# Transformer layer: banded attention, spatial gating, convolutional feed-forward block

A Trainium2 kernel in Tile, and a series of changes to it. Each change is traced through the code, then its result is given.

The kernel normalises and modulates 1152 tokens, runs a gated spatial branch and banded attention with cached sample keys, then the output projection and a gated feed-forward block with a short convolution. Most large matmuls use operands split into a high and a low part, three matmuls per pair, accumulated in PSUM; `product` forms the feed-forward products over blocks, and sums and differences of blocks, held in `opnd[0]` and `opnd[1]`. Large SBUF tiles share 14 slots of tag `s`, the weights loaded by `load_w` pass through 5 staging slots `wst` into 9 slots `wp`, and PSUM is divided into `mm` and `tp` tiles, with one `s` tile besides until `psum_phase(6, 2, 0)`. Tile orders data and slots with semaphores, while `tc.manual_schedule` fixes the code order on TensorE, ScalarE and VectorE from the output projection to the end of `f == 0`. Python generators such as `between()`, `block_pair_1()` and `down_steps()` are advanced in small steps to interleave that work.

## The inputs

The reference program's inputs, by name, type and shape:

~~~text
x_prompt: float32 [1, 1024, 1024]
x_sample: float32 [8, 16, 1024]
cache_attn_k: float32 [1, 8, 128, 8, 64]
cache_attn_v: float32 [1, 8, 128, 8, 64]
cache_ffn_conv: float32 [1, 8, 2, 2816]
c_prompt: float32 [1, 1024]
c_sample: float32 [8, 1024]
norm1_g: float32 [1, 1024]
norm2_g: float32 [1, 1024]
w_ada: float32 [1, 1024, 6144]
b_ada: float32 [1, 6144]
w_in: float32 [1, 1024, 4608]
q_norm_g: float32 [1, 64]
k_norm_g: float32 [1, 64]
rel_bias: float32 [1, 8, 257]
v_norm_g: float32 [1, 512]
w_spatial: float32 [1, 4, 128, 128]
b_spatial: float32 [1, 4, 128]
w_out_a: float32 [1, 512, 1024]
w_out_b: float32 [1, 512, 1024]
w_out: float32 [1, 1024, 1024]
w_ffn_in: float32 [1, 1024, 5632]
ffn_conv_w: float32 [1, 3, 2816]
ffn_conv_b: float32 [1, 2816]
w_ffn_out: float32 [1, 2816, 1024]
~~~

## The kernel

This version passes the check below. Parts that the changes do not touch are left out, as marked.

~~~python
from contextlib import ExitStack
from itertools import zip_longest
import concourse.bass as bass
import concourse.tile as tile
from concourse import mybir
from concourse._compat import with_exitstack
from concourse.masks import make_identity
F32 = mybir.dt.float32
F32R = mybir.dt.float32r
AF = mybir.ActivationFunctionType
ALU = mybir.AluOpType
AX = mybir.AxisListType
P = 128
D = 1024
KD = D // P
SEQ = 1024
NTP = SEQ // P
NT = NTP + 1
TOK = NT * P
CH = 384
NC = TOK // CH
QB = TOK // 4
DB, DS = 8, 16
H, DH = 8, 64
DA = H * DH
NPAIR = H // 2
NREL = 257
BAND = 640
DFF = 2816
NF = DFF // P
EPS = 1e-6
NEG = -1.0e30
@with_exitstack
def tile_layer(ctx: ExitStack, tc: tile.TileContext, io):
# ... lines 35 to 37 left out
    const = ctx.enter_context(tc.tile_pool(name="const", bufs=1))
    xp = ctx.enter_context(tc.tile_pool(name="xp", bufs=1))
    wp = ctx.enter_context(tc.tile_pool(name="wp", bufs=9))
    wst = ctx.enter_context(tc.tile_pool(name="wst", bufs=5))
    slot = ctx.enter_context(tc.tile_pool(name="slot", bufs=14))
    psums = ctx.enter_context(ExitStack())
    banks = {}
    def psum_phase(mm, tp, s):
        psums.close()
        pl = psums.enter_context(tc.tile_pool(name=f"psum{mm}{tp}{s}", bufs=1, space=bass.MemoryType.PSUM))
        banks.update(pool=pl, mm=mm, tp=tp, s=s)
    psum_phase(3, 3, 1)
    dram = ctx.enter_context(tc.tile_pool(name="dram", bufs=1, space=bass.MemoryType.DRAM))
    def dap(t, off, ap):
        return bass.AP(tensor=t.tensor, offset=t.offset + off, ap=ap)
    def stile(n, name, dt=F32):
        t = slot.tile([P, 1152], dt, tag="s", name=name)
        return t[:, :n]
    def mmps(name, n=512):
        return banks["pool"].tile([P, 512], F32, tag="mm", name=name, bufs=banks["mm"])[:, :n]
    def tpps(name, n=512):
        return banks["pool"].tile([P, 512], F32, tag="tp", name=name, bufs=banks["tp"])[:, :n]
    def sps2(name):
        return banks["pool"].tile([P, 2, 512], F32, tag="s", name=name, bufs=banks["s"])
    def split(hi, lo, src, eng=None):
        act.activation(hi, src, AF.Copy)
        (eng or dve).tensor_tensor(lo, src, hi.bitcast(F32), ALU.subtract)
    def load_w(src, shape, name, eng=None):
        n = 1
        for s in shape:
            n *= s
        st = wst.tile([P, 512], F32, tag="wst", name=f"{name}s")
        dst = st[:, :n]
        if len(shape) == 2:
            dst = dst.rearrange("p (a b) -> p a b", a=shape[0])
        if len(shape) == 3:
            dst = dst.rearrange("p (c a b) -> p c a b", c=shape[0], a=shape[1])
            for i in range(shape[0]):
                sp.dma_start(dst[:, i], src[:, i])
        else:
            sp.dma_start(dst, src)
        w = wp.tile([P, 2, 512], F32R, tag="w", name=name)
        split(w[:, 0, :n], w[:, 1, :n], st[:, :n], eng)
        return w
    def mm3(ps, pairs):
        n = len(pairs)
        for i, (ah, al, bh, bl) in enumerate(pairs):
            pe.matmul(ps, lhsT=ah, rhs=bh, start=(i == 0), stop=False)
            pe.matmul(ps, lhsT=ah, rhs=bl, start=False, stop=False)
            pe.matmul(ps, lhsT=al, rhs=bh, start=False, stop=(i == n - 1))
    def mm_tok(ps, xT, w, t, n):
        c, o = divmod(t * P, CH)
        hi, lo = xT[0][c], xT[1][c]
        mm3(ps, [(hi[:, k, o:o + P], lo[:, k, o:o + P], w[k][:, 0, :n], w[k][:, 1, :n]) for k in range(len(w))])
    def mm_feat(ps, xT, w, o, c):
        hi, lo = xT[0][c], xT[1][c]
        mm3(ps, [(w[k][:, 0, o:o + P], w[k][:, 1, o:o + P], hi[:, k, :], lo[:, k, :]) for k in range(len(w))])
    def new_xT(name):
        return [[xp.tile([P, KD, CH], F32R, tag=f"x{a}{c}", name=f"{name}{a}{c}") for c in range(NC)] for a in range(2)]
    ident = const.tile([P, P], F32, name="ident")
    make_identity(nc, ident)
    mhalf = const.tile([P, 4], F32, name="mhalf")
    pool.memset(mhalf, -0.5)
    def rstd_of(ss, n, width, pl, name):
        r = pl.tile([P, n], F32, tag=f"rs{n}", name=name, bufs=3)
        pool.tensor_scalar(r, ss, 1.0 / width, EPS, ALU.mult, ALU.add)
        pool.tensor_tensor(r, r, mhalf[:, 0:n], ALU.pow)
        return r
    NPAR = 2 * KD + KD + KD + 4 * NF + 1
    parT = const.tile([P, P], F32, name="parT")
    G2 = const.tile([P, KD, 9], F32, name="G2")
    S2 = const.tile([P, KD, 9], F32, name="S2")
    ada_d = dram.tile([3, P, 512], F32, name="ada_d")
    mb_d = dram.tile([KD, P, TOK], F32, name="mb_d")
    ga_d = dram.tile([KD, P, TOK], F32, name="ga_d")
    x1_d = dram.tile([TOK, D], F32, name="x1_d")
    aT_d = [dram.tile([P, TOK], F32, name=f"aT_d{f}") for f in range(NF)]
    rel_d = dram.tile([H, 512], F32, name="rel_d")
    relx_d = dram.tile([H, P, 512], F32, name="relx_d")
    x_p = io["x_prompt"].rearrange("b s d -> (b s) d")
    x_s = io["x_sample"].rearrange("b s d -> (b s) d")
    def xrows(t):
        return x_p[t * P:(t + 1) * P, :] if t < NTP else x_s
    w_in = io["w_in"][0]
    w_ada = io["w_ada"][0]
    cond = ctx_h.enter_context(tc.tile_pool(name="cond", bufs=1))
    cT = cond.tile([P, KD, 32], F32, name="cT")
    bp = ctx_h.enter_context(tc.tile_pool(name="bp", bufs=1))
    G1 = bp.tile([P, KD, 9], F32, name="G1")
    S1 = bp.tile([P, KD, 9], F32, name="S1")
    craw = stile(D, "craw")
    parr = cond.tile([P, P], F32, name="parr")
# ... lines 130 to 132 left out
    def load_x(c):
        buf = xp.tile([P, 3, D], F32, tag=f"x{c}2", name=f"xin{c}") if c < 2 else None
        for t in range(3 * c, 3 * c + 3):
            xts[t] = stile(D, f"x{t}") if buf is None else buf[:, t - 3 * c, :]
            sp.dma_start(xts[t], xrows(t))
            little()
            yield
    small = []
    def little():
        if small:
            sp.dma_start(*small.pop(0))
    def feat_rows(t):
        return t.rearrange("o (f p) -> (o f) p", p=P)
# ... lines 146 to 153 left out
    def load_ada(q):
        for u in (0, 2, 1, 3):
            dst = stile(D, f"adaw0_{q}_{u}").rearrange("p (k n) -> p k n", k=4)
            c0 = (u // 2) * D + q * 256
            r0 = (u % 2) * 512
            sp.dma_start(dst, w_ada[r0:r0 + 512, c0:c0 + 256].rearrange("(k r) n -> r k n", k=4))
            little()
            ada_u[q, u] = dst
            yield
    def both(*gens):
        for _ in zip_longest(*gens):
            pass
    both(load_ada(0), load_x(0))
    def load_block(src, n0, n, name, nk=KD, eng=None):
        return [load_w(src[k * P:(k + 1) * P, n0:n0 + n], [n], f"{name}_{k}", eng) for k in range(nk)]
    def load_pairs(src, n0, name, nk=KD):
        w = []
        for k in range(0, nk, 2):
            t = load_w(src[k * P:(k + 2) * P, n0:n0 + 256].rearrange("(k r) n -> r k n", k=2), [2, 256], f"{name}_{k}")
            w += [t[:, :, 0:256], t[:, :, 256:512]]
        return w
# ... lines 175 to 178 left out
    for k in range(KD):
        pe.transpose(ps[:, k * 9:(k + 1) * 9], csil[0:9, k * P:(k + 1) * P], ident[0:9, 0:9])
    dve.tensor_copy(cT[:, :, 0:9], ps[:, 0:9 * KD].rearrange("p (k r) -> p k r", k=KD))
    def normalise(xt, pl, jk, nm):
        ss = pl.tile([P, 1], F32, tag="ss", name=f"{nm}ss", bufs=4)
        act.activation(jk, xt, AF.Square, accum_out=ss)
        r = rstd_of(ss, 1, D, pl, f"{nm}r")
        dve.tensor_scalar(xt, xt, r, None, ALU.mult)
    def transpose_k(c, k, xs, nm):
        ps = tpps(f"{nm}ps{c}_{k}", CH)
        for i in range(3):
            pe.transpose(ps[:, i * P:(i + 1) * P], xs[i][:, k * P:(k + 1) * P], ident)
        return ps
    def modulate(xT, c, k, x, G, S, pl, nm, tag="modt", bufs=3):
        npr = CH if c < NC - 1 else CH - P
        t = pl.tile([P, CH], F32, tag=tag, name=f"{nm}t{c}_{k}", bufs=bufs)
# ... lines 195 to 221 left out
    def ada_T(sb, g):
        pst = tpps(f"adat{g}")
        for b in range(4):
            pe.transpose(pst[:, b * P:(b + 1) * P], sb[:, b * P:(b + 1) * P], ident)
        return pst.rearrange("p (b j r) -> p j b r", b=4, j=4)
    def bc9(v):
        return v.unsqueeze(2).to_broadcast([P, KD, 9])
    h1T = new_xT("h1T")
    wv = []
    NE = 5
    vbps = [mmps(f"vbps{t}") for t in range(3)]
    jps = sps2("jps").rearrange("p a b -> p (a b)")
    def mm_tok_k(ps, xT, w, t, k, n):
        c, o = divmod(t * P, CH)
        ah, al = xT[0][c][:, k, o:o + P], xT[1][c][:, k, o:o + P]
        pe.matmul(ps, lhsT=ah, rhs=w[:, 0, :n], start=(k == 0), stop=False)
        pe.matmul(ps, lhsT=ah, rhs=w[:, 1, :n], start=False, stop=False)
        pe.matmul(ps, lhsT=al, rhs=w[:, 0, :n], start=False, stop=(k == KD - 1))
    def vb_early(q, c):
        for k in (2 * q, 2 * q + 1):
            for t in range(3 * c, min(3 * c + 3, NE)):
                mm_tok_k(vbps[t], h1T, wv[k], t, k, 512)
    def load_wv(q):
        for k in (2 * q, 2 * q + 1):
            wv.append(load_w(w_in[k * P:(k + 1) * P, 2048:2560], [512], f"wv_{k}", pool))
    def ada_mm(q):
        ps = tpps(f"adaps0_{q}", P)
        for k in range(KD):
            for j in range(4):
                pe.matmul(ps[32 * j:32 * j + 32, :], lhsT=cT[:, k, :], rhs=ada_u[q, 2 * (j // 2) + k // 4][:, k % 4, (j % 2) * P:(j % 2 + 1) * P], start=(k == 0), stop=(k == KD - 1))
        return ps
    def shift_scale(q, ps):
        sb = bp.tile([P, P], F32, tag="adasb", name=f"adasb0_{q}", bufs=2)
        dve.tensor_copy(sb, ps)
        pst = tpps(f"adat0_{q}", P)
        pe.transpose(pst, sb, ident)
        pv = pst.rearrange("p (j r) -> p j r", j=4)
        qs = slice(2 * q, 2 * q + 2)
        def per_feature(v):
            return v[:, qs].unsqueeze(2).to_broadcast([P, 2, 9])
        dve.tensor_tensor(G1[:, qs, :], pv[:, 2:4, 0:9], per_feature(adab[:, KD:]), ALU.add)
        dve.tensor_tensor(G1[:, qs, :], G1[:, qs, :], per_feature(n1g), ALU.mult)
        dve.tensor_tensor(S1[:, qs, :], pv[:, 0:2, 0:9], per_feature(adab[:, 0:KD]), ALU.add)
    def modulate_q(c, q):
        for k in (2 * q, 2 * q + 1):
            modulate(h1T, c, k, xk[c][k], G1, S1, bp, "h1")
    xk = []
    ps0 = ada_mm(0)
    ps = tpps("parps")
    pe.transpose(ps[:, 0:NPAR], parr[0:NPAR, :], ident[0:NPAR, 0:NPAR])
    dve.tensor_copy(parT[:, 0:NPAR], ps[:, 0:NPAR])
    adab = parT[:, 0:2 * KD]
    dve.tensor_scalar(adab[:, KD:], adab[:, KD:], 1.0, None, ALU.add)
    n1g = parT[:, 2 * KD:3 * KD]
    n2g = parT[:, 3 * KD:4 * KD]
    convw = parT[:, 4 * KD:4 * KD + 3 * NF].rearrange("p (j f) -> p j f", j=3)
    convb = parT[:, 4 * KD + 3 * NF:NPAR - 1]
    qgc = const.tile([P, 1], F32, name="qgc")
    dve.tensor_scalar(qgc, parT[:, NPAR - 1:NPAR], DH ** -0.5, None, ALU.mult)
# ... lines 281 to 307 left out
    def ada_rest():
        for g in (1, 2):
            ps = tpps(f"adaps{g}")
            for k in range(KD):
                st = [stile(D, f"adaw{g}_{k}_{hf}") for hf in range(2)]
# ... lines 313 to 334 left out
    if True:
        vg = bp.tile([P, 512], F32, name="vg")
        sp.dma_start(vg, dap(io["v_norm_g"], 0, [[0, P], [1, 512]]))
        bsp = bp.tile([P, 4, P], F32, name="bsp")
# ... lines 339 to 341 left out
        wsT = bp.tile([P, 4, P], F32, name="wsT")
        ps = tpps("wsps")
        for g in range(4):
            pe.transpose(ps[:, g * P:(g + 1) * P], wsr[:, g, :], ident)
        dve.tensor_copy(wsT, ps.rearrange("p (g t) -> p g t", g=4))
        pool.affine_select(wsT, wsT, pattern=[[0, 4], [1, P]], compare_op=ALU.is_ge, fill=0.0, base=0, channel_multiplier=-1)
        wss = bp.tile([P, 4, P], F32, name="wss")
        pool.memset(wss, 0.0)
# ... lines 350 to 352 left out
        def mix_tile(t, vn):
            ws = wsT if t < NTP else wss
            mp = tpps(f"mixps{t}")
            for g in range(4):
                pe.matmul(mp[:, g * P:(g + 1) * P], lhsT=vn[:, g * P:(g + 1) * P], rhs=ws[:, g, :], start=True, stop=True)
# ... lines 358 to 371 left out
        for t in range(NT):
# ... lines 373 to 377 left out
            gv = bp.tile([P, 512], F32, tag="gv", name=f"gv{t}", bufs=2)
            act.activation(gv, ps, AF.Gelu_apprx_tanh)
            vn = bp.tile([P, 512], F32, tag="vn", name=f"vn{t}", bufs=2)
            ss = bp.tile([P, 1], F32, tag="ss", name=f"vss{t}", bufs=4)
            act.activation(vn, gv, AF.Square, accum_out=ss)
            r = rstd_of(ss, 1, 512, bp, f"vr{t}")
            dve.scalar_tensor_tensor(vn, gv, r, vg, ALU.mult, ALU.mult)
            if t == NTP:
# ... lines 386 to 391 left out
        for g in range(4):
# ... lines 393 to 395 left out
            for c in range(NC):
                cs = slice(c * CH, (c + 1) * CH)
                ps = mmps(f"ubps{g}_{c}", CH)
                mm_feat(ps, h1T, wu, (g % 2) * P, c)
                u = bp.tile([P, 512], F32, tag="gv", name=f"u{g}_{c}", bufs=2)[:, :CH]
# ... lines 401 to 415 left out
        for blk in range(4):
# ... lines 417 to 428 left out
            for i in range(2):
                for c in range(NC):
                    cs = slice(c * CH, (c + 1) * CH)
                    ps = mmps(f"pbps{blk}_{i}_{c}", CH)
                    mm3(ps, [(wb[k][:, 0, i * P:(i + 1) * P], wb[k][:, 1, i * P:(i + 1) * P], obT[0][k][:, cs], obT[1][k][:, cs]) for k in range(4)])
                    dve.tensor_tensor(sgs[i][:, cs], ps, sgs[i][:, cs], ALU.mult)
                sp.dma_start(mb_d[2 * blk + i], sgs[i])
        for _ in ada_steps:
            pass
    ctx_h.close()
    oaT = []
    with tc.tile_pool(name="atp", bufs=1) as atp:
        kg = atp.tile([P, DH], F32, name="kg")
# ... lines 442 to 447 left out
        def out_rows(new, cached, t, c0, n):
            if t < NTP:
                return io[new].rearrange("o b s h d -> (o b s) (h d)")[(t - 4) * P:(t - 3) * P, c0:c0 + n]
            return io[cached].rearrange("o b s h d -> (o b s) (h d)")[:, c0:c0 + n]
# ... lines 452 to 469 left out
        def project_qk(p):
# ... lines 471 to 477 left out
            def finish(t, qk):
                tp = mmps(f"qkt{p}_{t}")
                pe.transpose(tp[:, 0:P], qk[:, 0:P], ident)
                pe.transpose(tp[:, P:2 * P], qk[:, P:2 * P], ident)
                kt = tp[:, P:2 * P]
                made.add((p, t))
                if t == NTP:
                    act.activation(sqT[:, p, :], tp[:, 0:P], AF.Copy, scale=qgc)
                    dve.tensor_copy(skT[:, p, :], kt)
                    return
                ts_ = slice(t * P, (t + 1) * P)
                for e in range(2):
                    hs, os_ = halves(e)
# ... lines 491 to 495 left out
            for t in range(NT):
                ps = mmps(f"qkps{p}_{t}", 2 * P)
                mm_tok(ps, h1T, w, t, 2 * P)
                qk = atp.tile([P, 2 * P], F32, tag="qk", name=f"qk{p}_{t}", bufs=3)
                act.activation(qk, ps, AF.Square)
                ss = atp.tile([P, 4], F32, tag="ss4", name=f"ss{p}_{t}", bufs=3)
                dve.tensor_reduce(ss, qk.rearrange("p (a d) -> p a d", a=4), AX.X, ALU.add)
                r = rstd_of(ss, 4, DH, atp, f"qr{p}_{t}")
                dve.tensor_tensor(qk.rearrange("p (a d) -> p a d", a=4), ps.rearrange("p (a d) -> p a d", a=4), r.unsqueeze(2).to_broadcast([P, 4, DH]), ALU.mult)
                kv = qk[:, P:2 * P].rearrange("p (a d) -> p a d", a=2)
# ... lines 506 to 515 left out
        def softmax_rows(s, ssum, m):
            dve.tensor_scalar(m, m, -1.0, None, ALU.mult)
            act.activation(s, s, AF.Exp, bias=m, accum_out=ssum)
            dve.reciprocal(ssum, ssum)
            dve.tensor_scalar(s, s, ssum, None, ALU.mult)
        def load_bias(p):
            bias = []
            for e in range(2):
                h = 2 * p + e
                b = atp.tile([P, BAND], F32, tag="bias", name=f"bias{h}", bufs=2)
# ... lines 526 to 532 left out
        def halves(e):
            return slice(64 * e, 64 * e + 64), slice(64 - 64 * e, 128 - 64 * e)
        qls = [atp.tile([P, 2, P], F32R, name=f"ql{i}") for i in range(2)]
        for ql in qls:
            pool.memset(ql.bitcast(F32), 0.0)
        def queries(p, t):
            qd = atp.tile([P, 2, P], F32R, tag="qd", name=f"qd{p}_{t}", bufs=2)
# ... lines 540 to 548 left out
        def attend(p, t, e, out):
# ... lines 550 to 556 left out
            L = min(BAND, (t + 1) * P)
# ... lines 558 to 562 left out
            for i in range(n2):
                kc = slice(k0 + i * lh, k0 + (i + 1) * lh)
                pe.matmul(sps[:, i, :lh], lhsT=qd[:, e, :], rhs=kk[e][:, kc], start=True, stop=False)
                pe.matmul(sps[:, i, :lh], lhsT=ql[:, e, :], rhs=kk[e][:, kc], start=False, stop=True)
            if e == 0 and t + 1 < NTP:
                out["q"][t + 1] = queries(p, t + 1)
            s = atp.tile([P, BAND], F32, tag="sc", name=f"sc{p}_{t}_{e}", bufs=2)
            st = atp.tile([P, 4], F32, tag="st", name=f"st{p}_{t}_{e}", bufs=5)
# ... lines 571 to 573 left out
            pT = atp.tile([P, BAND], F32, tag="pT", name=f"pT{p}_{t}_{e}", bufs=3)
            for b0 in range(0, nk, 4):
                nb = min(4, nk - b0)
                tp = tpps(f"ptp{p}_{t}_{e}_{b0}")
                for i in range(nb):
                    pe.transpose(tp[:, i * P:(i + 1) * P], s[:, (b0 + i) * P:(b0 + i + 1) * P], ident)
                act.activation(pT[:, b0 * P:(b0 + nb) * P], tp[:, :nb * P], AF.Copy)
            yield
            out[t, e] = pT
            if e == 1:
                o = tpps(f"o{p}_{t}", P)
                for i in range(nk):
                    for x in range(2):
# ... lines 587 to 590 left out
        def sample_setup():
            qs = stile(DB * NPAIR * 32 + P, "qbd")
            bc, bn = qs[:, DB * NPAIR * 32:], atp.tile([P, DS], F32, name="bn")
            qbd = qs[:, 0:DB * NPAIR * 32].rearrange("p (b a q) -> p b a q", b=DB, a=NPAIR)
            pool.memset(qbd, 0.0)
            for e in range(2):
                hs = slice(64 * e, 64 * e + 64)
                dve.tensor_copy(qbd[hs, :, :, DS * e:DS * (e + 1)], sqT[hs].rearrange("p a (b q) -> p b a q", b=DB))
            for h in range(H):
                hr = slice(DS * h, DS * (h + 1))
                sp.dma_start(bc[hr, :], dap(relx_d, h * P * 512 + 254, [[511, DS], [1, P]]))
                sp.dma_start(bn[hr, :], dap(relx_d, h * P * 512 + 382, [[511, DS], [1, DS]]))
            return qbd, bc, bn
        def sample(b):
# ... lines 605 to 611 left out
            for a in range(NPAIR):
                pe.transpose(tp[:, a * P:(a + 1) * P], ckv[:, a * P:(a + 1) * P], ident)
            ckT = ckv[:, 0:DA]
            act.activation(ckT, tp, AF.Copy)
            yield
            sps = tpps(f"ss{b}", 2 * P).rearrange("p (i n) -> p i n", i=2)
            for a in range(NPAIR):
                rs = slice(32 * a, 32 * a + 32)
                pe.matmul(sps[rs, 0, 0:P], lhsT=qbd[:, b, a, :], rhs=ckT[:, a * P:(a + 1) * P], start=True, stop=True)
                pe.matmul(sps[rs, 1, 0:P], lhsT=qbd[:, b, a, :], rhs=skT[:, a, :], start=True, stop=True)
            s = atp.tile([P, BAND], F32, tag="sc", name=f"ssc{b}", bufs=2)
            st = atp.tile([P, 4], F32, tag="st", name=f"sst{b}", bufs=5)
# ... lines 624 to 628 left out
            yield
            tp2 = tpps(f"spt{b}")
            for i in range(2):
                pe.transpose(tp2[:, i * P:(i + 1) * P], s[:, i * P:(i + 1) * P], ident)
            pT = atp.tile([P, BAND], F32, tag="pT", name=f"spT{b}", bufs=3)
            act.activation(pT[:, :2 * P], tp2[:, :2 * P], AF.Copy)
            yield
            o = tpps(f"so{b}")
            for a in range(NPAIR):
                rs = slice(32 * a, 32 * a + 32)
                pe.matmul(o[rs, 0:P], lhsT=pT[:, 32 * a:32 * a + 32], rhs=ckv[:, DA + a * P:DA + (a + 1) * P], start=True, stop=False)
                pe.matmul(o[rs, 0:P], lhsT=pT[:, P + 32 * a:P + 32 * a + 32], rhs=sv[:, a * P:(a + 1) * P], start=False, stop=True)
            ob = atp.tile([P, P], F32, tag="qk", name=f"sob{b}", bufs=3)
            dve.tensor_copy(ob, o[:, 0:P])
            yield
            ot = tpps(f"sot{b}")
            pe.transpose(ot[:, 0:P], ob, ident)
            for e in range(2):
                hs = slice(64 * e, 64 * e + 64)
                dve.tensor_copy(oaS[hs, :, DS * b:DS * (b + 1)], ot[hs, 0:P].rearrange("p (a e q) -> p a e q", a=NPAIR, e=2)[:, :, e, :])
            yield
        def gate_a(blk):
            wg = load_pairs(w_in, 2560 + 256 * blk, f"wga{blk}")
            for i in range(2):
                for c in range(NC):
                    ps = mmps(f"gaps{blk}_{i}_{c}", CH)
                    mm_feat(ps, h1T, wg, i * P, c)
                    g = wst.tile([P, 512], F32, tag="wst", name=f"ga{blk}_{i}_{c}")[:, :CH]
                    act.activation(g, ps, AF.Copy)
                    sp.dma_start(ga_d[2 * blk + i, :, c * CH:(c + 1) * CH], g)
                    yield
        for _ in project_v(0):
            pass
        qf = stile(SEQ, "qf")
        sqk = stile(2 * P * NPAIR, "sqk")
# ... lines 664 to 670 left out
        def rest(p):
            return [(qks[p], 0.3)] * 2
        def qk(p, n=NT):
            return [(qks[p], 2.7)] * n
        def gate(n):
            return [(gates, 3.9)] * n
# ... lines 677 to 682 left out
        def step():
            for g in list(live):
                if next(g, live) is live:
                    live.remove(g)
        for p in range(NPAIR):
            out = {}
            units = [(attend(p, t, e, out), 0.4 + min(t + 1, 5) / 5) for t in range(NTP) for e in range(2)]
            if p == NPAIR - 1:
                su = [(sample(b), 0.8) for b in range(DB)]
                units = units[:4] + [u for i in range(DB) for u in (units[4 + i], su[i])] + units[4 + DB:]
            fill = fills[p]
            share = sum(f[1] for f in fill) / sum(u[1] for u in units)
            owed = 0.0
            for u, w in units:
# ... lines 697 to 699 left out
                owed += w * share
                while fill and owed >= 0.5 * fill[0][1]:
                    f, w = fill.pop(0)
                    next(f)
                    owed -= w
            for f, w in fill:
                next(f)
        while live:
            step()
    def gate_rows(g, j, gp, gs):
        base = (g * P + 32 * j) * 512
        sp.dma_start(gp, dap(ada_d, base, [[0, P], [1, 512]]))
        for b in range(DB):
            sp.dma_start(gs[DS * b:DS * (b + 1), :], dap(ada_d, base + (1 + b) * 512, [[0, DS], [1, 512]]))
    psum_phase(6, 2, 0)
    oah = [[], []]
    for p in range(NPAIR):
        hi, lo = stile(TOK, f"oah{p}", F32R), stile(TOK, f"oal{p}", F32R)
        for c in range(NC):
            cs = slice(c * CH, (c + 1) * CH)
            if c < NC - 1:
                split(hi[:, cs], lo[:, cs], oaT[p][:, cs])
# ... lines 722 to 728 left out
    with tc.tile_pool(name="mp", bufs=1) as mp_:
        for j in range(KD):
# ... lines 731 to 737 left out
            for c in range(NC):
                cs = slice(c * CH, (c + 1) * CH)
                ps = mmps(f"paps{j}_{c}", CH)
                mm3(ps, [(wa[k][:, 0, i * P:(i + 1) * P], wa[k][:, 1, i * P:(i + 1) * P], oah[0][k][:, cs], oah[1][k][:, cs]) for k in range(4)])
                m = mp_.tile([P, CH], F32, tag="m", name=f"m{j}_{c}", bufs=3)
# ... lines 743 to 745 left out
    NV = 306
    def staged(name, n=512):
        return wst.tile([P, 512], F32, tag="wst", name=name)[:, :n]
    class Operands:
        def __init__(self, u):
            self.u, self.g, self.r = u, {}, {}
        def raws(self, names):
            for n in names:
                self.r[n] = stile(4 * QB, f"raw{n}{self.u}").rearrange("p (k n) -> p k n", k=4)
        def slots(self, names):
            for n in names:
                self.g[n] = [stile(4 * QB, f"op{n}{self.u}", F32R).rearrange("p (k n) -> p k n", k=4)]
        def chunks(self, c, names):
            ts = [xp.tile([P, 10, QB], F32R, tag=f"x{a}{c}", name=f"op{self.u}{a}{c}") for a in range(2)]
            for i, n in enumerate(names[:4]):
                self.g[n] = [ts[i // 2][:, 4 * (i % 2):4 * (i % 2) + 4, :]]
            self.g[names[4]] = [t[:, 8:10, :] for t in ts]
        def at(self, op, k):
            r = []
            for part in "hl":
                g = self.g[op + part]
                r.append(g[0][:, k, :] if len(g) == 1 else g[k // 2][:, k % 2, :])
            return r
        def sum(self, dst, x, y, op, a=0, b=QB):
            dve.tensor_tensor(*(self.r[n][:, :, a:b] for n in (dst, x, y)), op)
        def split(self, op, src):
            h, l, r = self.g[op + "h"], self.g[op + "l"], [self.r[src]]
            n = max(len(h), len(l))
            for i in range(n):
                hh, ll, rr = (g[i] if len(g) == n else g[0][:, 2 * i:2 * i + 2, :] for g in (h, l, r))
                act.activation(hh, rr, AF.Copy)
                dve.tensor_tensor(ll, rr, hh.bitcast(F32), ALU.subtract)
        def modulated(self, name, k, x, o, on_act=True):
            t = self.r[name][:, k % 4, o:o + x.shape[-1]]
            if on_act:
                act.activation(t, x, AF.Identity, bias=S2[:, k, 0:1], scale=G2[:, k, 0:1])
            else:
                dve.tensor_scalar(t, x, G2[:, k, 0:1], S2[:, k, 0:1], ALU.mult, ALU.add)
        def modulated_samples(self, name, h, x, o):
            t = self.r[name][:, :, o:o + P].rearrange("p k (b s) -> p k b s", b=DB)
            ks = slice(4 * h, 4 * h + 4)
            for v, src, op in ((G2, x.rearrange("p (k b s) -> p k b s", k=4, b=DB), ALU.mult), (S2, t, ALU.add)):
                dve.tensor_tensor(t, src, v[:, ks, 1:9].unsqueeze(3).to_broadcast([P, 4, DB, DS]), op)
    def x1_T(ts, k, nm):
        ps = tpps(f"h2ps{nm}_{k}", P * len(ts))
        for i, t in enumerate(ts):
            pe.transpose(ps[:, i * P:(i + 1) * P], x1[t][:, k * P:(k + 1) * P], ident)
        return ps
    opnd = [Operands(0), Operands(1)]
    RAWS = ["11", "12", "21", "22"]
    SUMS = {"S1": ("S1", "21", "22", ALU.add), "S3": ("21", "11", "21", ALU.subtract), "S2": ("11", "S1", "11", ALU.subtract), "S4": ("12", "12", "11", ALU.subtract)}
    HOME = {"A11": "11", "A12": "12", "A22": "22", "S1": "S1", "S3": "21", "S2": "11", "S4": "12"}
    def sums(o, names, a=0, b=QB):
        for n in names:
            o.sum(*SUMS[n], a, b)
    def low_slot(o, n):
        o.slots([n + "l"])
        o.split(n, HOME[n])
    ORDER = [NTP] + list(range(NTP))
    def between():
        o = opnd[0]
        yield 1, True, 0.65, 0.7
        o.raws(RAWS[:2])
        for h in range(2):
            ps = tpps(f"h2psS_{h}")
            for i in range(4):
                pe.transpose(ps[:, i * P:(i + 1) * P], x1[NTP][:, (4 * h + i) * P:(4 * h + i + 1) * P], ident)
            o.modulated_samples(RAWS[h], h, ps, 0)
            yield 1, True, 0.0, 1.4
        for k in range(KD):
            o.modulated(RAWS[k // 4], k, x1_T((0, 1), k, "0")[:, 0:QB - P], P)
            yield 1, True, 0.45, 0.0
        o.raws(RAWS[2:])
        yield 2, False, 1.3, 1.4
        o.chunks(0, ("A11h", "A11l", "A12h", "A12l", "A22h"))
        for n in ("A11", "A12"):
            o.split(n, HOME[n])
            yield 3, True, 1.3, 1.4
        for k in range(KD):
            o.modulated(RAWS[2 + k // 4], k, x1_T((1, 2, 3), k, "1")[:, 32:32 + QB], 0)
            yield 3, True, 0.65, 0.0
        o.raws(["S1"])
        for n in ("S1", "S3", "S2", "S4"):
            sums(o, (n,))
            yield 3, True, 0.0, 1.4
        for n in ("S2", "S1"):
            o.slots((n + "h", n + "l"))
            o.split(n, HOME[n])
            yield 3, True, 1.3, 1.4
        yield 5, False, 1.3, 1.4
        o.chunks(1, ("S3h", "S3l", "A22l", "S4h", "S4l"))
        for n in ("S3", "A22", "S4"):
            o.split(n, HOME[n])
            yield 5, False, 1.3, 1.4
    def block_pair_1():
# ... lines 841 to 847 left out
        for t in (6, 7):
# ... lines 849 to 853 left out
            for h in range(2):
                ps = tpps(f"h2ps{t}_{h}")
                for i in range(4):
                    pe.transpose(ps[:, i * P:(i + 1) * P], x1[t][:, (4 * h + i) * P:(4 * h + i + 1) * P], ident)
                    o.modulated(RAWS[2 + h], 4 * h + i, ps[:, i * P:(i + 1) * P], 32 + P * (t - 6))
            yield
# ... lines 860 to 862 left out
        low_slot(o, "S2")
        yield
        sums(o, ("S4",))
        low_slot(o, "S1")
        yield
        low_slot(o, "S3")
        yield
        o.split("A22", "22")
        yield
        o.slots(["S4h"])
        low_slot(o, "S4")
        yield
    nrm = ctx.enter_context(tc.tile_pool(name="nrm", bufs=1))
    g1pool = ExitStack()
    ow = g1pool.enter_context(tc.tile_pool(name="ow", bufs=1))
    g1p, g1s, junk2 = (ow.tile([P, D], F32, name=n) for n in ("g1p", "g1s", "junk2"))
    for j in range(2):
        gate_rows(1, j, g1p[:, 512 * j:512 * (j + 1)], g1s[:, 512 * j:512 * (j + 1)])
    x1 = [stile(D, f"x1_{t}") for t in range(NT)]
    w_o = io["w_out"][0]
    wfi = io["w_ffn_in"][0].rearrange("(h k p) (a n) -> h p k a n", h=2, p=P, a=2)
    def up_weights(f, W):
        raw = {}
        for h in range(2):
            for a in range(2):
# ... lines 888 to 891 left out
        def put(name, src):
            w = wp.tile([P, 2, 512], F32R, tag="w", name=f"w{name}_{f}")
            split(w[:, 0, :], w[:, 1, :], src)
            W[name] = w
# ... lines 896 to 916 left out
    W = [{} for _ in range(NF)]
    ws = [up_weights(f, W[f]) for f in range(NF)]
    by_hand = ctx.enter_context(ExitStack())
    by_hand.enter_context(tc.manual_schedule(engines={pe.engine, act.engine, dve.engine}))
    passes = [(0, ORDER[:5]), (1, ORDER), (0, ORDER[5:])]
    def wo_tiles(blk, i, wo):
        for k in range(KD):
            wo.append(load_w(w_o[k * P:(k + 1) * P, 512 * blk:512 * (blk + 1)], [512], f"wo{i}_{k}"))
            yield
# ... lines 926 to 928 left out
    credit = {"act": 0.0, "dve": 0.0}
    fill = between()
    item = next(fill)
    def spend(a, d):
        credit["act"] -= a
        credit["dve"] -= d
    def fill_in(e):
        while e is not None and min(credit.values()) > 0:
            t, scaled, a, d = e
            if not ((scaled_at.get(t, 1 << 20) <= step_n) if scaled else halves_done[t] == 2):
                break
            spend(a, d)
            e = next(fill, None)
        return e
    def scale_tile(t, ss):
        r = rstd_of(ss, 1, D, nrm, f"x1n{t}r")
        later.append((step_n + 3, lambda: dve.tensor_scalar(x1[t], x1[t], r, None, ALU.mult)))
        scaled_at[t] = step_n + 5
    def square_tile(t):
        ss = nrm.tile([P, 1], F32, tag="ss", name=f"x1n{t}ss", bufs=4)
        act.activation(junk2, x1[t], AF.Square, accum_out=ss)
        later.append((step_n + 1, lambda: scale_tile(t, ss)))
    def do_later():
        for e in [e for e in later if e[0] <= step_n]:
            later.remove(e)
            e[1]()
    pair1 = block_pair_1()
    wos = [[] for _ in passes]
    loads = [wo_tiles(blk, i, wos[i]) for i, (blk, _) in enumerate(passes)] + [ws[0]]
    for _ in loads[0]:
        pass
    for i, (blk, tiles) in enumerate(passes):
        for t in tiles:
            bs = slice(512 * blk, 512 * (blk + 1))
            xr = ow.tile([P, 512], F32, tag="xr", name=f"xr{blk}_{t}", bufs=4)
            sp.dma_start(xr, xrows(t)[:, bs])
# ... lines 965 to 967 left out
            for k in range(KD):
                w = wos[i][k]
                for n, (a, b) in enumerate(((hi, 0), (hi, 1), (lo, 0))):
                    pe.matmul(ps, lhsT=a[:, k, o:o + P], rhs=w[:, b, :], start=(k == n == 0), stop=(k == KD - 1 and n == 2))
                step_n += 1
                for e in credit:
                    credit[e] = min(credit[e] + 0.72, 2.0)
                if t == tiles[-1] and next(loads[i + 1], loads) is not loads:
                    spend(0.63, 0.69)
                do_later()
                item = fill_in(item)
                if i == 2 and t == tiles[-1]:
                    for _ in fill:
                        pass
                    next(pair1)
            gt = g1p if t < NTP else g1s
            dve.tensor_tensor(x1[t][:, bs], ps, gt[:, bs], ALU.mult)
            (pool if i < 2 else dve).tensor_tensor(x1[t][:, bs], x1[t][:, bs], xr, ALU.add)
            spend(0.0, 0.7 if i < 2 else 1.4)
            halves_done[t] += 1
            if halves_done[t] == 2:
                spend(1.25, 0.75)
                sp.dma_start(x1_d[t * P:(t + 1) * P, :], x1[t])
                later.append((step_n + 2, lambda t=t: square_tile(t)))
    for _ in ws[0]:
        pass
    n = 0
    while later or n < 3:
# ... lines 996 to 1001 left out
    fp = ctx.enter_context(tc.tile_pool(name="fp", bufs=1))
    glast = fp.tile([P, 512], F32, name="glast")
    ccT = fp.tile([P, 3, P], F32, name="ccT")
    def vtile(name, n=QB):
        return fp.tile([P, NV], F32, tag="v", name=name, bufs=16)[:, :n]
# ... lines 1007 to 1010 left out
    for i in range(3):
        n = min(P, 2 * DB * NF - i * P)
        sp.dma_start(ccr[0:n, i, :], ccsrc[i * P:i * P + n, :])
    ps = tpps("ccps")
    for i in range(3):
        pe.transpose(ps[:, i * P:(i + 1) * P], ccr[:, i, :], ident)
    dve.tensor_copy(ccT, ps[:, 0:3 * P].rearrange("p (a b) -> p a b", a=3))
    ccv = ccT.rearrange("p a b -> p (a b)")[:, 0:2 * DB * NF].rearrange("p (b j f) -> p f b j", b=DB, j=2)
    pool.memset(glast[:, 18 * NF:], 0.0)
    glv = glast[:, 0:18 * NF].rearrange("p (r f) -> p f r", f=NF)
    def product(ps, u, op, w, begin):
        n = 0
        for k in range(4):
            hi, lo = opnd[u].at(op, k)
            ks = slice(k * P, (k + 1) * P)
            for wj, x in ((0, hi), (0, lo), (1, hi)):
                pe.matmul(ps, lhsT=w[:, wj, ks], rhs=x, start=(begin and n == 0), stop=(n == 11), skip_group_check=True)
                n += 1
    halo = [None]
    def gate_rows_in(f, c, fill):
        gp = vtile(f"gp{f}_{c}", NV)
        if c == 0:
# ... lines 1033 to 1036 left out
        halo[0] = gp[:, npr:npr + 2]
        fill(gp[:, 2:2 + npr], QB - npr, QB)
        sg = None
        if c == 0:
            sg = gp[:, npr + 2:npr + 2 + DB * 18].rearrange("p (b s) -> p b s", b=DB)
            fill(sg[:, :, 2:18], 0, P)
            dve.tensor_copy(sg[:, :, 0:2], ccv[:, f, :, :])
            dve.tensor_copy(glv[:, f, 2:18].rearrange("p (b j) -> p b j", b=DB), sg[:, :, 16:18])
# ... lines 1045 to 1059 left out
    def gated(f, c, gc, up):
        dve.tensor_tensor(gc, gc, up, ALU.mult)
        sp.dma_start(aT_d[f][:, c * QB:(c + 1) * QB], gc)
    def unit(f, u, W):
        ca, cb = 2 * u, 2 * u + 1
        X, Y, Z = (mmps(f"{n}{f}_{u}", QB) for n in "XYZ")
# ... lines 1066 to 1070 left out
        def sum_in(dst, a, b):
            y, x = Y[:, a:b], x1c[:, a:b]
            if len(dst.shape) == 3:
                y, x = (v.rearrange("p (b s) -> p b s", b=DB) for v in (y, x))
            dve.tensor_tensor(dst, y, x, ALU.add)
# ... lines 1076 to 1090 left out
        def copy_in(dst, a, b):
            src = X[:, a:b]
            if len(dst.shape) == 3:
                src = src.rearrange("p (b s) -> p b s", b=DB)
            act.activation(dst, src, AF.Copy)
# ... lines 1096 to 1102 left out
    def conv_rows():
        tp = tpps("glt")
        for i in range(4):
            pe.transpose(tp[:, i * P:(i + 1) * P], glast[:, i * P:(i + 1) * P], ident)
        glo = staged("glo").rearrange("p (i n) -> p i n", i=4)
        dve.tensor_copy(glo, tp.rearrange("p (i n) -> p i n", i=4))
        cp = io["o_cp"].rearrange("o b j (f p) -> (o b j f) p", p=P)
        cs_ = io["o_cs"].rearrange("o b j (f p) -> (o b j f) p", p=P)
        n0 = 2 * NF
        sp.dma_start(cp, glo[0:n0, 0, :])
        sp.dma_start(cs_[0:P - n0, :], glo[n0:P, 0, :])
        for i in range(1, 4):
            n = min(P, 18 * NF - i * P)
            sp.dma_start(cs_[i * P - n0:i * P - n0 + n, :], glo[0:n, i, :])
    def down_steps():
        for g in range(3):
            ts = ORDER[3 * g:3 * g + 3]
            acc, ops = {}, {}
            def weights(f):
                a = load_w(aT_d[f][:, g * CH:(g + 1) * CH], [CH], f"a{g}_{f}")
                w = [load_w(wfo[f * P:(f + 1) * P, hf * 512:(hf + 1) * 512], [512], f"wfo{g}_{f}_{hf}") for hf in range(2)]
                ops[f] = a, w
            def step(f, t, hf):
                a, w = ops[f]
                o = slice(ts.index(t) * P, (ts.index(t) + 1) * P)
                if f == 0:
                    acc[t, hf] = mmps(f"fops{t}_{hf}")
                for i, (x, y) in enumerate(((0, 0), (0, 1), (1, 0))):
                    pe.matmul(acc[t, hf], lhsT=a[:, x, o], rhs=w[hf][:, y, :], start=(f == 0 and i == 0), stop=(f == NF - 1 and i == 2))
            weights(0)
            for f in range(NF - 2):
                if f:
                    weights(f)
                for t in ts:
                    for hf in range(2):
                        step(f, t, hf)
                        if g == 0 and f == 0:
                            yield
                if g == 0 and f == 0:
                    conv_rows()
                    g2p, g2s = stile(D, "g2p"), stile(D, "g2s")
                    for j in range(2):
                        gate_rows(2, 2 + j, g2p[:, 512 * j:512 * (j + 1)], g2s[:, 512 * j:512 * (j + 1)])
            for f in (NF - 2, NF - 1):
                weights(f)
            for t in ts:
                xr = stile(D, f"x1r{t}")
                sp.dma_start(xr, x1_d[t * P:(t + 1) * P, :])
                y = stile(D, f"y{t}")
                gt = g2p if t < NTP else g2s
                dst = io["o_yp"].rearrange("b s d -> (b s) d")[t * P:(t + 1) * P, :] if t < NTP else io["o_ys"].rearrange("b s d -> (b s) d")
                for hf in range(2):
                    for f in (NF - 2, NF - 1):
                        step(f, t, hf)
                    hs = slice(512 * hf, 512 * (hf + 1))
                    dve.tensor_tensor(y[:, hs], acc[t, hf], gt[:, hs], ALU.mult)
                    dve.tensor_tensor(y[:, hs], y[:, hs], xr[:, hs], ALU.add)
                    sp.dma_start(dst[:, hs], y[:, hs])
    prev = None
    for f in range(NF):
        nxt = ws[f + 1] if f + 1 < NF else iter(())
        for u in range(2):
            g = unit(f, u, W[f])
            for i in range(5):
                next(g)
                if prev is not None and i < 2:
                    next(prev)
                if f == 0 and (u, i) >= (0, 2):
                    next(pair1, None)
                if u == 1 or i >= 3:
                    next(nxt, None)
                if (f, u) == (NF - 1, 1) and i >= 2:
                    next(down)
            prev = g
        if f == 0:
            by_hand.close()
        if f == NF - 2:
            down = down_steps()
    for _ in range(2):
        next(prev)
        next(down)
    for _ in down:
        pass
_INS = ["x_prompt", "x_sample", "cache_attn_k", "cache_attn_v", "cache_ffn_conv", "c_prompt", "c_sample",
        "norm1_g", "norm2_g", "w_ada", "b_ada", "w_in", "q_norm_g", "k_norm_g", "rel_bias", "v_norm_g",
        "w_spatial", "b_spatial", "w_out_a", "w_out_b", "w_out", "w_ffn_in", "ffn_conv_w", "ffn_conv_b", "w_ffn_out"]
_OUTS = [("o_yp", (1, 1024, 1024)), ("o_ys", (8, 16, 1024)), ("o_kp", (1, 1, 512, 8, 64)), ("o_vp", (1, 1, 512, 8, 64)),
         ("o_cp", (1, 1, 2, 2816)), ("o_ks", (1, 8, 16, 8, 64)), ("o_vs", (1, 8, 16, 8, 64)),
         ("o_spv", (1, 8, 16, 4, 128)), ("o_cs", (1, 8, 2, 2816))]
def kernel(**inputs):
# ... lines 1193 to 1197 left out
    for name in _INS:
        a = _np.ascontiguousarray(inputs[name])
        arrays[f"in_{name}_dram"] = a
        io[name] = nc.dram_tensor(f"in_{name}_dram", a.shape, mybir.dt.from_np(a.dtype), kind="ExternalInput").ap()
    for name, shape in _OUTS:
        io[name] = nc.dram_tensor(f"{name}_dram", shape, F32, kind="ExternalOutput").ap()
# ... lines 1204 to 1208 left out
~~~

## The check

Each version is built for the chip and then run in the instruction-level simulator with its race detector on. The run must end, and the outputs must be finite and agree with the reference within bounds. A version can fail by a data race (a PSUM bank conflict among them), a semaphore race, a deadlock, NaN or inf, wrong values, a read of memory that it has not written, or a refusal by the build. The simulator fills memory that was never written with NaN and refuses most reads of bytes that still belong to an earlier tile. Tile gives a tile its slot at its first write; tiles of one tag take their slots in the order in which the code first writes them, while other ready work may be reordered; a deadlock over slots is found when the kernel is built.

## Change 1, to the kernel above

~~~diff
--- before.py
+++ after.py
@@ -1116,7 +1116,7 @@
             sp.dma_start(cs_[i * P - n0:i * P - n0 + n, :], glo[0:n, i, :])
     def down_steps():
         for g in range(3):
-            ts = ORDER[3 * g:3 * g + 3]
+            ts = range(3 * g, 3 * g + 3)
             acc, ops = {}, {}
             def weights(f):
                 a = load_w(aT_d[f][:, g * CH:(g + 1) * CH], [CH], f"a{g}_{f}")
@@ -1124,7 +1124,7 @@
                 ops[f] = a, w
             def step(f, t, hf):
                 a, w = ops[f]
-                o = slice(ts.index(t) * P, (ts.index(t) + 1) * P)
+                o = slice((t - 3 * g) * P, (t - 3 * g + 1) * P)
                 if f == 0:
                     acc[t, hf] = mmps(f"fops{t}_{hf}")
                 for i, (x, y) in enumerate(((0, 0), (0, 1), (1, 0))):
~~~

The down projection now takes its token tiles in each group as `range(3 * g, 3 * g + 3)` instead of from `ORDER`, and computes the column offset `o` from `t - 3 * g`. Two things are to be checked: whether the columns of `aT_d[f]` selected by `o` hold the tokens of tile `t`, and whether the `yield`s of `down_steps` still match the `next(down)` calls.

`between()` puts the sample tile, tile 8, at columns 0 to 127 with `o.modulated_samples(RAWS[h], h, ps, 0)`. It puts prompt tokens 0 to 159 after it, from `x1_T((0, 1), k, "0")[:, 0:QB - P], P`, where `QB` is 288. The next quarter starts at row 32 of tile 1, token 160. `gated` stores quarter `c` at `aT_d[f][:, c * QB:(c + 1) * QB]`, so the 128-column block `j` of `aT_d[f]` holds tile `ORDER[j]`: block 0 is tile 8, block 1 is tile 0, block 8 is tile 7.

The new `o` plus the load's `g * CH` equals 128 times `t`. `step` therefore reads block `t`: tile 0 gets the sample tokens, tiles 1 to 8 get the tokens of tile `t - 1`. `xr`, `gt` and `dst` still go by `t`, so every row joins its own residual and gate to another token's projection.

Three tiles and two halves still give six `yield`s, against five `next(down)` calls and the closing `for _ in down`. The control flow holds and all data is finite, but `o_yp` and `o_ys` are wrong throughout.

Verdict: it gives wrong values.

Result: the version gave wrong values.

~~~text
output 0 (1, 1024, 1024): relative error 7.393e-01 (under 2e-2 is asked for); farthest at (0, 22, 617): -13.369409561157227 for 25.7884521484375
output 1 (8, 16, 1024): relative error 7.838e-01 (under 2e-2 is asked for); farthest at (3, 5, 550): 20.529754638671875 for -12.988201141357422
output 2 (1, 1, 512, 8, 64): relative error 6.410e-07 (under 2e-2 is asked for); farthest at (0, 0, 31, 6, 10): 6.620189666748047 for 6.620173454284668
output 3 (1, 1, 512, 8, 64): relative error 6.766e-07 (under 2e-2 is asked for); farthest at (0, 0, 308, 0, 25): -8.740370750427246 for -8.74039077758789
output 4 (1, 1, 2, 2816): relative error 1.744e-06 (under 2e-2 is asked for); farthest at (0, 0, 1, 1270): 8.841949462890625 for 8.841927528381348
[cut]
~~~

## Change 2, to the kernel above

~~~diff
--- before.py
+++ after.py
@@ -1130,15 +1130,16 @@
                 for i, (x, y) in enumerate(((0, 0), (0, 1), (1, 0))):
                     pe.matmul(acc[t, hf], lhsT=a[:, x, o], rhs=w[hf][:, y, :], start=(f == 0 and i == 0), stop=(f == NF - 1 and i == 2))
             weights(0)
+            weights(1)
             for f in range(NF - 2):
-                if f:
-                    weights(f)
+                if f and f < NF - 3:
+                    weights(f + 1)
                 for t in ts:
                     for hf in range(2):
                         step(f, t, hf)
                         if g == 0 and f == 0:
                             yield
-                if g == 0 and f == 0:
+                if g == 0 and f == 3:
                     conv_rows()
                     g2p, g2s = stile(D, "g2p"), stile(D, "g2s")
                     for j in range(2):
~~~

In `down_steps`, `weights` now runs one `f` ahead of `step`, and `conv_rows` with the `g2p`/`g2s` loads moves from `f == 0` to `f == 3`. Two things are to be checked: whether the nine `wp` slots can hold the operands of `weights(0)` and `weights(1)` while the last `unit` still reads its `W`, and whether every `f` is loaded exactly once before its `step`.

Each `weights(f)` makes three `wp` tiles, one from `aT_d[f]` and two from `wfo`, so the two leading calls ask for six of nine. For `f == NF - 1` the generator `nxt` is `iter(())`, so the tiles of `W[NF - 1]` are all first written before these six. A split whose slot is still held by `W` is not ready and waits. What frees that slot is a matmul in `product`, which reads `opnd` and `W`, both written earlier, and does not need `weights(1)`: its `mm` tile may come after an `acc` tile in the order of first writes, but the `step` calls of `f == 0` read only `ops[0]`, as before the change. `by_hand.close()` came after `f == 0`, so such a matmul may run while `step` waits. Afterwards nine slots are three sets: `weights(f + 1)` reuses the set of `f - 2`, whose `step` calls stand earlier in the code.

`NF` is 22. The leading calls load 0 and 1, the loop loads `f + 1` for `f` from 1 to 18, which is 2 to 19, and the last loop loads 20 and 21. Each is loaded once, ahead of its `step`.

At `f == 3` the six `yield`s of `f == 0` have passed, and `g2p` and `g2s` are written before the tile loop that reads them.

Verdict: it passes the check.

Result: the version passed the check.

## Change 3, to the kernel above

~~~diff
--- before.py
+++ after.py
@@ -945,7 +945,7 @@
         later.append((step_n + 3, lambda: dve.tensor_scalar(x1[t], x1[t], r, None, ALU.mult)))
         scaled_at[t] = step_n + 5
     def square_tile(t):
-        ss = nrm.tile([P, 1], F32, tag="ss", name=f"x1n{t}ss", bufs=4)
+        ss = ow.tile([P, 1], F32, tag="ss", name=f"x1n{t}ss", bufs=4)
         act.activation(junk2, x1[t], AF.Square, accum_out=ss)
         later.append((step_n + 1, lambda: scale_tile(t, ss)))
     def do_later():
~~~

The sum-of-squares tile `ss` in `square_tile` is now allocated from the pool `ow` instead of `nrm`, while `rstd_of` still takes its result from `nrm`. Two things are to be checked: whether `ow` stays open until the last `scale_tile` has read its `ss`, and whether `ow` has room in SBUF for the four buffers of the added tag.

`square_tile` already writes `junk2`, a tile of `ow`, in the activation that fills `ss`. It then queues `scale_tile(t, ss)` for one step later, where `rstd_of` reads `ss` in `pool.tensor_scalar(r, ss, ...)`. The last tile of the last pass ends at step 144, so its square falls at step 146 and its `scale_tile` at step 147. The loop `while later or n < 3:` continues while `later` has an entry, so that read is issued inside it. The close of `g1pool` is among the lines left out; it likely comes after the last square, which writes `junk2`, and the next pool, `fp`, opens after the loop. Tiles complete at least eight steps apart, and each `ss` is written and read one step apart, so four buffers are ample.

For room, `nrm` and `ow` are opened within three lines of each other, `nrm` first. Four buffers of `[P, 1]` in F32 leave the one and enter the other, so the sum while both are open is unchanged. `atp` closed before either opened, so its space is untouched, and `r` keeps its three buffers of tag `rs1` in `nrm`. The write by ScalarE and the read by GpSimd are ordered by Tile's tracking of the tile, whatever its pool.

Verdict: it passes the check.

Result: the version passed the check.
